# A change to a kernel

A Trainium2 kernel in raw Bass. Each change is traced through the code before it is run; then its result is given, and at the end why.

## The inputs

From the reference program:

~~~python
D_MODEL = 1024
BATCH = 1
SEQ = 256
DEPTH = 2
EPS = 1e-6
D_MIX = D_MODEL
LRU_WIDTH = D_MIX // 2
LRU_BLOCKS = 8
LRU_BLOCK_W = LRU_WIDTH // LRU_BLOCKS
LRU_C = 8.0
CONV_W = 4
N_HEADS = 8
QK_NOPE = 64
QK_ROPE = 32
V_HEAD = 64
Q_LORA = 256
KV_LORA = 128
ROPE_THETA = 10000.0
Q_BLOCK = 128
IN_SPLITS = (LRU_WIDTH, 2 * LRU_WIDTH, 2 * LRU_WIDTH + Q_LORA,
             2 * LRU_WIDTH + Q_LORA + KV_LORA)
IN_COLS = 2 * LRU_WIDTH + Q_LORA + KV_LORA + QK_ROPE
D_FF_DENSE = 2816
N_EXPERTS = 8
TOP_K = 2
D_FF_EXPERT = 1792
N_DENSE = (DEPTH + 1) // 2
N_MOE = DEPTH // 2
kernel_name = "hymba_rglru_mla_moe_trunk"
_drawn_inputs = setup_inputs
def setup_inputs(seed: int = 0) -> dict:
    key = jax.random.key(seed)
    ks = jax.random.split(key, 32)
    f32 = jnp.float32
    def nrm(k, shape, fan_in):
        return jax.random.normal(k, shape, f32) * (fan_in ** -0.5)
    def gain(k, shape):
        return 1.0 + 0.02 * jax.random.normal(k, shape, f32)
    def bias(k, shape):
        return 0.02 * jax.random.normal(k, shape, f32)
    u = jax.random.uniform(ks[10], (DEPTH, LRU_WIDTH), f32, minval=0.9, maxval=0.999)
    a0 = u ** (1.0 / LRU_C)
    lru_lambda = jnp.log(a0) - jnp.log1p(-a0)
    return {
        "x": jax.random.normal(ks[0], (BATCH, SEQ, D_MODEL), f32),
        "positions": jnp.broadcast_to(jnp.arange(SEQ, dtype=jnp.int32), (BATCH, SEQ)),
        "norm_mix": gain(ks[1], (DEPTH, D_MODEL)),
        "w_in": nrm(ks[2], (DEPTH, D_MODEL, IN_COLS), D_MODEL),
        "conv_w": nrm(ks[3], (DEPTH, CONV_W, LRU_WIDTH), CONV_W),
        "conv_b": bias(ks[4], (DEPTH, LRU_WIDTH)),
        "lru_wa": nrm(ks[5], (DEPTH, LRU_BLOCKS, LRU_BLOCK_W, LRU_BLOCK_W), LRU_BLOCK_W),
        "lru_ba": bias(ks[6], (DEPTH, LRU_BLOCKS, LRU_BLOCK_W)),
        "lru_wx": nrm(ks[7], (DEPTH, LRU_BLOCKS, LRU_BLOCK_W, LRU_BLOCK_W), LRU_BLOCK_W),
        "lru_bx": bias(ks[8], (DEPTH, LRU_BLOCKS, LRU_BLOCK_W)),
        "lru_lambda": lru_lambda,
        "q_norm": gain(ks[11], (DEPTH, Q_LORA)),
        "w_uq": nrm(ks[12], (DEPTH, Q_LORA, N_HEADS * (QK_NOPE + QK_ROPE)), Q_LORA),
        "kv_norm": gain(ks[13], (DEPTH, KV_LORA)),
        "w_ukv": nrm(ks[14], (DEPTH, KV_LORA, N_HEADS * (QK_NOPE + V_HEAD)), KV_LORA),
        "w_out": nrm(ks[15], (DEPTH, D_MIX, D_MODEL), D_MIX),
        "norm_ffn": gain(ks[16], (DEPTH, D_MODEL)),
        "dense_w_gate": nrm(ks[17], (N_DENSE, D_MODEL, D_FF_DENSE), D_MODEL),
        "dense_w_up": nrm(ks[18], (N_DENSE, D_MODEL, D_FF_DENSE), D_MODEL),
        "dense_w_down": nrm(ks[19], (N_DENSE, D_FF_DENSE, D_MODEL), D_FF_DENSE),
        "router_w": nrm(ks[20], (N_MOE, D_MODEL, N_EXPERTS), D_MODEL),
        "expert_w_gate": nrm(ks[21], (N_MOE, N_EXPERTS, D_MODEL, D_FF_EXPERT), D_MODEL),
        "expert_w_up": nrm(ks[22], (N_MOE, N_EXPERTS, D_MODEL, D_FF_EXPERT), D_MODEL),
        "expert_w_down": nrm(ks[23], (N_MOE, N_EXPERTS, D_FF_EXPERT, D_MODEL), D_FF_EXPERT),
        "norm_final": gain(ks[24], (D_MODEL,)),
    }
def setup_inputs(seed=0):
    import zlib
    import numpy as np
    out = dict(_drawn_inputs(seed))
    spreads = {}
    factors = {'lru_ba': 21.452, 'lru_bx': 8.0, 'q_norm': 5.045, 'kv_norm': 3.364, 'norm_final': 8.116}
    for name, (base, spread) in spreads.items():
        noise = np.random.default_rng([zlib.crc32(name.encode()), seed]).standard_normal(out[name].shape)
        drawn = base * np.exp(spread * noise) if base else spread * noise
        out[name] = __import__('jax').numpy.asarray(drawn.astype(out[name].dtype))
    for name, factor in factors.items():
        out[name] = (out[name] * factor).astype(out[name].dtype)
    return out
~~~

## The kernel

This version passes the check below. Parts that the changes do not touch are left out, as marked.

~~~python
import math
from contextlib import ExitStack
import numpy as np
import concourse.bass as bass
from concourse import mybir
P = 128
F32, F32R, I32, U32 = mybir.dt.float32, mybir.dt.float32r, mybir.dt.int32, mybir.dt.uint32
ALU = mybir.AluOpType
ACT = mybir.ActivationFunctionType
AX = mybir.AxisListType.X
EPS = 1e-6
CONV_W = 4
# ... lines 13 to 15 left out
HALF = QK_ROPE // 2
ROPE_THETA = 10000.0
TOP_K = 2
# ... lines 19 to 21 left out
CHUNK = 2048
FW = 256
MASKED = -1e30
def trunk(nc, x, positions, norm_mix, w_in, conv_w, conv_b, lru_wa, lru_ba, lru_wx, lru_bx,
          lru_lambda, q_norm, w_uq, kv_norm, w_ukv, w_out, norm_ffn, dense_w_gate, dense_w_up,
          dense_w_down, router_w, expert_w_gate, expert_w_up, expert_w_down, norm_final, out):
    DEPTH, D, IN_COLS = w_in.shape
    SEQ = x.shape[1]
    NB = SEQ // P
    KT = D // P
    LW = conv_w.shape[2]
    LT = LW // P
    QL, KVL = w_uq.shape[1], w_ukv.shape[1]
    CT = (QL + KVL) // P
    ZT = IN_COLS - 2 * LW
    E = expert_w_gate.shape[1]
# ... lines 38 to 43 stand in the diff
        order = []
        for s in range(units + 2):
            if s < units:
                order += [("gu", s, 0), ("gu", s, 1)]
# ... lines 48 to 50 left out
    DENSE_ORDER = ffn_order(DENSE_UNITS)
    EXPERT_ORDER = ffn_order(UNITS)
    FIRST = {("mix", 0): 0, ("dense", 0): MIX_CHUNKS,
             ("mix", 1): MIX_CHUNKS + len(DENSE_ORDER)}
    EXPERT0 = FIRST["mix", 1] + MIX_CHUNKS
    PER_JOB = len(EXPERT_ORDER)
    assert PER_JOB % RAW == 0 and PER_JOB % SPLIT == 0
    DENSE_U = DENSE_UNITS * NB
    SLOTS = 3
    ctx = ExitStack()
    with ctx:
        def sb(name, shape, dt=F32):
            return ctx.enter_context(nc.sbuf_tensor(name, shape, dt))
        def sem(name):
            return ctx.enter_context(nc.semaphore(name))
# ... lines 66 to 68 left out
        xs = sb("xs", [P, NB, D])
        xn = sb("xn", [P, NB, D])
        act_hi = sb("act_hi", [P, KT, SEQ], F32R)
        act_lo = sb("act_lo", [P, KT, SEQ], F32R)
        sm_hi = sb("sm_hi", [P, SLOTS, NB, FW], F32R)
# ... lines 74 to 83 stand in the diff
        ts = sb("ts", [P, LT, SEQ])
        kcat = sb("kcat", [P, NB, N_HEADS, QK])
        vv = sb("vv", [P, NB, N_HEADS, V_HEAD])
        cn = tr[:, 0:CT, :].rearrange("p t n -> p (t n)").rearrange("p (b n) -> p b n", b=NB)
        qcat = xn[:, :, 0:N_HEADS * QK].rearrange("p b (h d) -> p b h d", h=N_HEADS)
        qkT = sb("qkT", [QK, 2, 2 * SEQ])
        pr = sb("pr", [P, 2, 3 * P])
        pT = sb("pT", [P, 2, 3 * P])
        rope_a = ts[:, 0, :].rearrange("p (h d) -> p h d", h=N_HEADS)
# ... lines 93 to 98 stand in the diff
        prm = sb("prm", [P, 102])
        lru_c = sb("lru_c", [P, 3, DEPTH * LT])
        pos_i = sb("pos_i", [P, NB], I32)
# ... lines 102 to 104 left out
        turn = yg[:, 1, 0:2 * NB * HALF].rearrange("p (w b n) -> p w b n", w=2, b=NB)
# ... lines 106 to 115 left out
        nmx = sb("nmx", [P, 2, 2])
        rs = sb("rs", [P, 2, 2])
        ri = sb("ri", [P, 2, 2])
# ... lines 119 to 143 stand in the diff
        landed = [sem(f"landed{i}") for i in range(RAW)]
        hi_made, lo_made = sem("hi_made"), sem("lo_made")
        used = sem("used")
        x_in, rows_in, pos_in, rw_in, wout_s = sem("x_in"), sem("rows_in"), sem("pos_in"), sem("rw_in"), sem("stored")
        bd_in, grow_in = sem("bd_in"), sem("grow_in")
        bd_zero, consts = sem("bd_zero"), sem("consts")
        prm_t, prm_r = sem("prm_t"), sem("prm_r")
        lam_e, lru_r = sem("lam_e"), sem("lru_r")
        angle_r, trig_r = sem("angle_r"), sem("trig_r")
        ss_r, rstd_r, xn_a, xn_v = sem("ss_r"), sem("rstd_r"), sem("xn_a"), sem("xn_v")
        nT, nT_hi, nT_lo = sem("nT"), sem("nT_hi"), sem("nT_lo")
        xl_r, yg_r = sem("xl_r"), sem("yg_r")
        zss_r, zrstd_r, cn_r, kr_r, kr_c = sem("zss_r"), sem("zrstd_r"), sem("cn_r"), sem("kr_r"), sem("kr_c")
        cT, cT_hi, cT_lo = sem("cT"), sem("cT_hi"), sem("cT_lo")
        q_c, q_r, k_a, k_v = sem("q_c"), sem("q_r"), sem("k_a"), sem("k_v")
        xc_r, gate_p, gate_t = sem("xc_r"), sem("gate_p"), sem("gate_t")
        sq_r, gin_r, gth_r, gg_r, iw_r = sem("sq_r"), sem("gin_r"), sem("gth_r"), sem("gg_r"), sem("iw_r")
        lru_o, lru_hi, lru_lo = sem("lru_o"), sem("lru_hi"), sem("lru_lo")
        qkT_p, qkT_r, s_p, s_r, p_r, pn_r, pT_p, pT_r, o_p, o_hi, o_lo = (
            sem("qkT_p"), sem("qkT_r"), sem("s_p"), sem("s_r"), sem("p_r"), sem("pn_r"), sem("pT_p"),
            sem("pT_r"), sem("o_p"), sem("o_hi"), sem("o_lo"))
        mix_r = sem("mix_r")
        gu_p, sg_r, hid_r, hT_p, hT_hi, hT_lo = (
            sem("gu_p"), sem("sg_r"), sem("hid_r"), sem("hT_p"), sem("hT_hi"), sem("hT_lo"))
        y_r = sem("y_r")
# ... lines 169 to 178 stand in the diff
            n = [0]
            def step(*ins):
                n[0] += 1
                ins[-1].then_inc(s, 1)
                eng.wait_ge(s, n[0])
# ... lines 184 to 190 left out
        def nth(first, c, i=0):
            return first + c + i * PER_JOB
# ... lines 193 to 203 left out
        def load_ffn(eng, order, first, gate, up, down, i=0):
            g, u = by_tile(gate), by_tile(up)
            d = down.rearrange("(s p j) n -> s p (j n)", p=P, j=2)
            for c, (kind, s, k) in enumerate(order):
                r = raw[:, raw_slot(first, c), :]
                eng.wait_ge(lo_made, nth(first, c, i) - RAW + 1)
# ... lines 210 to 213 left out
                                      ).then_inc(landed[raw_slot(first, c)], 16)
                else:
# ... lines 216 to 224 stand in the diff
                if s >= 2:
                    chunk(c)
                    c += 1
                if s + 1 < units:
                    chunk(c)
                    c += 1
                if s >= 1:
                    turned(s - 1)
                if s + 1 < units:
# ... lines 234 to 239 stand in the diff
                    if b < nb - 1:
                        act.wait_ge(gu_p, s + 1)
                    else:
                        act.wait_ge(used, gu_done(s))
                    o = b if nb == 2 else s % 2
                    act.activation(sg[:, o, :], bank[4 + o][:, 0:FW], ACT.Silu).then_inc(sg_r, 1)
            def turned(s):
                for b in range(nb):
                    act.wait_ge(hT_p, u0 + nb * s + b + 1)
                    o = b if nb == 2 else s % 2
                    act.activation(sm_hi[:, s % SLOTS, b, :], bank[6 + o][:, 0:FW], ACT.Copy).then_inc(hT_hi, 1)
            return finish, turned
        def vec_unit_ops(dve, nb, u0):
            def finish(s):
                for b in range(nb):
                    dve.wait_ge(sg_r, u0 + nb * s + b + 1)
                    o = b if nb == 2 else s % 2
                    dve.tensor_tensor(hid[:, o, :], sg[:, o, :], bank[4 + o][:, FW:2 * FW], ALU.mult).then_inc(hid_r, 1)
            def turned(s):
                for b in range(nb):
                    dve.wait_ge(hT_hi, u0 + nb * s + b + 1)
                    o = b if nb == 2 else s % 2
                    dve.tensor_tensor(sm_lo[:, s % SLOTS, b, :], bank[6 + o][:, 0:FW],
                                      sm_hi[:, s % SLOTS, b, :].bitcast(F32), ALU.subtract).then_inc(hT_lo, 1)
            return finish, turned
        block = ctx.enter_context(nc.Block())
        @block.sync
        def _(sp):
# ... lines 268 to 283 left out
            def load_mix(l):
                first = FIRST["mix", l]
                for c, (wd, k, src) in enumerate(mix_sources(l)):
# ... lines 287 to 290 left out
                    for j in range(2):
                        ks, ns = ((slice(j * k // 2, (j + 1) * k // 2), slice(0, wd)) if k > 1 else
                                  (slice(0, 1), slice(j * wd // 2, (j + 1) * wd // 2)))
                        sp.dma_start(dst[:, ks, ns], src[:, ks, ns]).then_inc(landed[s], 16)
# ... lines 295 to 299 left out
            sp.wait_ge(bd_zero, 1)
            load_gates(0)
            load_mix(0)
            sp.wait_ge(gate_p, 1)
# ... lines 304 to 306 left out
            def job(i, e):
                load_ffn(sp, EXPERT_ORDER, EXPERT0, *(w[0, bass.ds(e, 1)].rearrange("o a b -> (o a) b")
                                                      for w in (expert_w_gate, expert_w_up, expert_w_down)), i=i)
# ... lines 310 to 318 stand in the diff
                sp.wait_ge(out_r, b + 1)
                sp.dma_start(out[0, b * P:(b + 1) * P, :], xn[:, b, :]).then_inc(wout_s, 16)
            sp.wait_ge(wout_s, 16 * NB)
        @block.gpsimd
        def _(pool):
# ... lines 324 to 330 left out
            pool.affine_select(out=ident[:], in_=ident[:], compare_op=ALU.not_equal, fill=1.0, base=0,
                               pattern=[[-1, P]], channel_multiplier=1)
# ... lines 333 to 336 left out
            pool.iota(i8[:], pattern=[[1, E]], base=0, channel_multiplier=0,
                      allow_small_or_imprecise_dtypes=True).then_inc(consts, 1)
# ... lines 339 to 342 left out
            for l in range(DEPTH):
# ... lines 344 to 359 left out
                pool.tensor_tensor(gg[:], gg[:], yg[:], ALU.mult).then_inc(gg_r, 1)
# ... lines 361 to 365 left out
            pool.wait_ge(lru_o, DEPTH)
            pool.dma_start(rw.rearrange("p (k e) -> p k e", k=KT), router_w[0].rearrange("(k p) e -> p k e", p=P)).then_inc(rw_in, 16)
            pool.dma_start(grow, norm_ffn[1].partition_broadcast(P)).then_inc(grow_in, 16)
            step(pool.memset(before, 1.0))
# ... lines 370 to 379 stand in the diff
        def _(act):
            step = stepper(act, a_ch)
            def hi(first, c, width=CHUNK, i=0):
                act.wait_ge(landed[raw_slot(first, c)], 32 * raw_turn(first, c, i))
                if isinstance(i, int) and i == 0 and first + c < SPLIT:
                    pass
                else:
                    act.wait_ge(used, nth(first, c, i) - SPLIT + 1)
                act.activation(w_hi[:, split_slot(first, c), 0:width], raw[:, raw_slot(first, c), 0:width],
                               ACT.Copy).then_inc(hi_made, 1)
# ... lines 390 to 395 left out
            def norm_split(k, gain0):
                for j in range(4):
                    act.wait_ge(nT, 4 * k + j + 1)
                    for t in range(2):
                        kt = 2 * j + t
                        ins = act.activation(act_hi[:, kt, :], bank[4 * (k % 2) + j][:, t * SEQ:(t + 1) * SEQ], ACT.Copy,
                                             scale=prm[:, gain0 + kt:gain0 + kt + 1])
# ... lines 403 to 410 left out
            for l in range(DEPTH):
# ... lines 412 to 458 left out
                for t in range(LT):
# ... lines 460 to 462 left out
                    ins = act.activation(tb[:, t, :], bank[4 + t // 2][:, (t % 2) * SEQ:(t % 2 + 1) * SEQ], ACT.Tanh,
                                         scale=0.5, bias=lru_c[:, 2, c:c + 1])
# ... lines 465 to 511 left out
                act.activation(act_hi[:, 0:LT, :], ts[:], ACT.Copy).then_inc(lru_hi, 1)
# ... lines 513 to 517 left out
                if l == 0:
                    f0 = FIRST["dense", 0]
# ... lines 520 to 555 stand in the diff
            step = stepper(dve, v_ch)
            def lo(first, c, width=CHUNK, i=0):
                s = split_slot(first, c)
                dve.wait_ge(hi_made, nth(first, c, i) + 1)
                dve.tensor_tensor(w_lo[:, s, 0:width], raw[:, raw_slot(first, c), 0:width],
                                  w_hi[:, s, 0:width].bitcast(F32), ALU.subtract).then_inc(lo_made, 1)
            def norm(k):
                dve.wait_ge(rstd_r, k + 1)
                dve.tensor_scalar(xn[:, 1, :], xs[:, 1, :], rstd[:, 1:2], None, ALU.mult).then_inc(xn_v, 1)
            def norm_split(k, gain0):
                for j in range(4):
                    dve.wait_ge(nT_hi, 4 * k + j + 1)
                    for t in range(2):
                        kt = 2 * j + t
# ... lines 570 to 612 left out
            for l in range(DEPTH):
# ... lines 614 to 728 left out
                dve.tensor_tensor(act_lo[:, 0:LT, :], ts[:], act_hi[:, 0:LT, :].bitcast(F32), ALU.subtract).then_inc(lru_lo, 1)
# ... lines 730 to 738 left out
                if l == 0:
                    f0 = FIRST["dense", 0]
# ... lines 741 to 747 stand in the diff
                            ins = dve.tensor_tensor(xs[:, b, 512 * j:512 * j + 512], xs[:, b, 512 * j:512 * j + 512], bank[2 * b + j][:], ALU.add)
                    ins.then_inc(y_r, 1)
# ... lines 750 to 755 stand in the diff
                ins = dve.max(top[:, b, :], lg[:, b, :])
            step(ins)
            dve.tensor_tensor(dif[:].unsqueeze(2), top[:, :, 0:1], top[:, :, 1:2], ALU.subtract).then_inc(lg_r, 1)
# ... lines 759 to 762 left out
            for b in range(NB):
                for k in range(TOP_K):
# ... lines 765 to 832 stand in the diff
            dve.wait_ge(xn_a, 2 * DEPTH + 1)
            for b in range(NB):
                dve.tensor_tensor(xn[:, b, :], xn[:, b, :], grow, ALU.mult).then_inc(out_r, 1)
        @block.tensor
        def _(pe):
            def chunk(first, c, i=0):
                pe.wait_ge(lo_made, nth(first, c, i) + 1)
                return split_slot(first, c)
# ... lines 841 to 844 left out
            def ffn_products(nb, units, order, first, u0, i):
                y0 = 0 if nb == 2 else 2
                def gate_up(s):
                    for b in range(nb):
                        if nb == 2 and s:
                            pe.wait_ge(hid_r, u0 + nb * (s - 1) + b + 1)
                        if nb == 1 and s != 1:
                            pe.wait_ge(hid_r, u0 + max(s - 1, 0))
                    for k in range(2):
                        c = order.index(("gu", s, k))
                        sl = chunk(first, c, i)
                        for b in range(nb):
                            o = bank[4 + (b if nb == 2 else s % 2)]
                            m = slice(b * P, (b + 1) * P)
                            for kk in range(4):
                                kt = 4 * k + kk
                                n = slice(kk * 2 * FW, (kk + 1) * 2 * FW)
                                ins = three(o[:], act_hi[:, kt, m], act_lo[:, kt, m], w_hi[:, sl, n], w_lo[:, sl, n],
                                            start=(kt == 0), stop=(kt == KT - 1))
                            if b == nb - 1:
                                ins.then_inc(used, 1)
                            elif k == 1:
                                ins.then_inc(gu_p, 1)
                def turn(s):
                    for b in range(nb):
                        u = u0 + nb * s + b
                        o = b if nb == 2 else s % 2
                        pe.wait_ge(hid_r, u + 1)
                        if nb == 2 and s:
                            pe.wait_ge(hT_lo, u - nb + 1)
                        if nb == 1 and s != 1:
                            pe.wait_ge(hT_lo, u0 + max(s - 1, 0))
                        h = hid[:, o, :].rearrange("p (n j) -> p j n", j=2)
                        for j in range(2):
                            ins = pe.transpose(bank[6 + o][:, j * P:(j + 1) * P], h[:, j, :], ident[:])
                        ins.then_inc(hT_p, 1)
                def down(s):
                    sl = chunk(first, order.index(("down", s, 0)), i)
                    for b in range(nb):
                        pe.wait_ge(hT_lo, u0 + nb * s + b + 1)
                        for j in range(2):
                            m = slice(j * P, (j + 1) * P)
                            for n in range(2):
                                w = slice(j * D + 512 * n, j * D + 512 * (n + 1))
                                ins = three(bank[y0 + 2 * b + n][:], sm_hi[:, s % SLOTS, b, m], sm_lo[:, s % SLOTS, b, m],
# ... lines 890 to 902 stand in the diff
                for kt in range(KT):
                    for b in range(NB):
                        c = (kt % 2) * SEQ + b * P
# ... lines 906 to 908 left out
            pe.wait_ge(consts, 1)
            pe.wait_ge(rows_in, 16 * 9)
            pe.transpose(bank[0][:, 0:102], rows, ident[0:102, 0:102]).then_inc(prm_t, 1)
            pe.wait_ge(prm_r, 1)
            for l in range(DEPTH):
# ... lines 914 to 916 left out
                for w in range(2):
                    for k in range(2):
# ... lines 919 to 922 left out
                        for kk in range(4):
                            kt = 4 * k + kk
# ... lines 925 to 930 left out
                for k in range(2):
# ... lines 932 to 934 left out
                    for kk in range(4):
                        kt = 4 * k + kk
# ... lines 937 to 1028 left out
                for c in range(4):
# ... lines 1030 to 1032 left out
                    for kk in range(2):
                        kt = 2 * c + kk
                        for b in range(NB):
                            for j in range(2):
                                m, n = slice(b * P, (b + 1) * P), slice(kk * D + 512 * j, kk * D + 512 * (j + 1))
                                ins = three(bank[2 * b + j][:], act_hi[:, kt, m], act_lo[:, kt, m], w_hi[:, s, n], w_lo[:, s, n],
                                            start=(kt == 0), stop=(kt == KT - 1))
                    ins.then_inc(used, 1)
# ... lines 1041 to 1047 stand in the diff
                for kt in range(KT):
                    ins = three(bank[0][:, b * E:(b + 1) * E], act_hi[:, kt, m], act_lo[:, kt, m], rw_hi[:, kt * E:(kt + 1) * E], rw_lo[:, kt * E:(kt + 1) * E],
                                start=(kt == 0), stop=(kt == KT - 1))
            ins.then_inc(lg_p, 1)
            pe.wait_ge(pick_r, 1)
            pe.wait_ge(consts, 2)
            pe.matmul(bank[1][:, 0:E], before, pick[:, 0, :], start=True, stop=True)
            pe.matmul(bank[1][:, E:2 * E], before, pick[:, 1, :], start=True, stop=False)
            pe.matmul(bank[1][:, E:2 * E], ones, pick[:, 0, :], start=False, stop=True)
# ... lines 1057 to 1089 stand in the diff
        'norm_final']
def kernel(**inputs):
    import concourse.bacc as _bacc
# ... lines 1093 to 1102 left out
~~~

## The check

Each version is built for the chip and then run in the instruction-level simulator with its race detector on. The run must end, and the outputs must be finite and agree with the reference within bounds. A version can fail by a data race, a semaphore race, a deadlock, NaN or inf, wrong values, a read of memory that it has not written, or a refusal by the build. The simulator fills memory that was never written with NaN and refuses most reads of bytes that still belong to an earlier tile.

## Change 1, to the kernel above

~~~diff
--- before.py
+++ after.py
@@ -38,6 +38,8 @@
     DENSE_UNITS = dense_w_gate.shape[2] // FW
     UNITS = expert_w_gate.shape[3] // FW
     SCALE = 1.0 / math.sqrt(QK)
+    MORE = (NB * P * TOP_K) // (P + 1)
+    JOBS = E + MORE
     assert NB == 2 and DEPTH == 2 and KT == 8 and LT == 4 and UNITS == 7 and SEQ == 256
     MIX_CHUNKS = 12
     def ffn_order(units):
@@ -74,10 +76,11 @@
         sm_lo = sb("sm_lo", [P, SLOTS, NB, FW], F32R)
         c_hi = sm_hi[:, :, 0, :]
         c_lo = sm_lo[:, :, 0, :]
-        xl = sb("xl", [P, LT, CONV_W - 1 + SEQ])
         xc = sb("xc", [P, LT, SEQ])
         yg = sb("yg", [P, LT, SEQ])
         gg = sb("gg", [P, LT, SEQ])
+        mixer_base = nc.sbuf_base
+        xl = sb("xl", [P, LT, CONV_W - 1 + SEQ])
         ta = sb("ta", [P, LT, SEQ])
         tb = sb("tb", [P, LT, SEQ])
         tr = sb("tr", [P, LT, SEQ])
@@ -93,6 +96,7 @@
         rope_b = ts[:, 1, :].rearrange("p (h d) -> p h d", h=N_HEADS)
         kr = sb("kr", [P, NB, QK_ROPE])
         gate_bd = sb("gate_bd", [P, 2, LT, P])
+        mixer_end = nc.sbuf_base
         ident = sb("ident", [P, P])
         mask = sb("mask", [P, 3 * P])
         rows = yg[0:102, 3, 0:P]
@@ -119,25 +123,34 @@
         grow = xc[:, :, :].rearrange("p t n -> p (t n)")
         sg = yg[:, 0:2, :]
         hid = yg[:, 2:4, :]
-        ysb = tr[:, :, :].rearrange("p t n -> p (t n)")
-        sel_s = ta[:, 0, :].rearrange("p (b n) -> p b n", b=NB)
-        sel_g = ta[:, 1, :].rearrange("p (b n) -> p b n", b=NB)
-        sel_t = ta[:, 2, :].rearrange("p (b n) -> p b n", b=NB)
+        expert_at = [mixer_base]
+        def over(name, shape, dt=F32R):
+            at = (expert_at[0] + 31) // 32 * 32
+            expert_at[0] = at + 4 * int(np.prod(shape[1:]))
+            assert expert_at[0] <= mixer_end
+            return nc.alloc_sbuf_tensor_at(name, shape, dt, offset=at)
+        xg_hi, xg_lo = over("xg_hi", [P, NB, D]), over("xg_lo", [P, NB, D])
+        y_hi, y_lo = over("y_hi", [P, D]), over("y_lo", [P, D])
+        sel = over("sel", [P, NB, P])
+        sel_t = over("sel_t", [P, NB, P])
+        xgain = over("xgain", [P, NB, D], F32)
+        wide = over("wide", [P, 2, MORE, NB, E], F32)
+        cur = over("cur", [P, 2, NB], F32)
+        ygate = over("ygate", [P, 1], F32)
         before = gg[:, 0, 0:P]
         ones = gg[:, 0, P:2 * P]
         slot = gg[:, 1, 0:P]
-        slot2 = gg[:, 1, P:2 * P]
         rw = gg[:, 3, 0:KT * E]
         rw_hi, rw_lo = (w[:, 0, 1, 0:KT * E] for w in (sm_hi, sm_lo))
         lg, top, topi, topf = (gg[:, 2, 16 * k:16 * k + 16].rearrange("p (b e) -> p b e", b=NB) for k in range(4))
         topi = topi.bitcast(U32)
         oh = gg[:, 2, 64:64 + 2 * NB * E].rearrange("p (k b e) -> p k b e", k=2, b=NB)
-        pick, gates, place = (gg[:, 3, 64 + 16 * k:80 + 16 * k].rearrange("p (b e) -> p b e", b=NB) for k in range(3))
+        pick = gg[:, 3, 64:80].rearrange("p (b e) -> p b e", b=NB)
+        gates, place = (gg[:, 3, 80 + NB * JOBS * k:80 + NB * JOBS * (k + 1)].rearrange("p (b e) -> p b e", b=NB) for k in range(2))
         i8 = sb("i8", [P, E])
         dif = sb("dif", [P, NB])
         tw = sb("tw", [P, 2, NB])
-        cur = sb("cur", [P, 2, NB])
-        jb = gg[0:1, 3, 128:128 + 4 * E].rearrange("p (k e) -> p k e", k=4)
+        jb = gg[:, 3, 160:160 + 8 * E].rearrange("p (k e) -> p k e", k=8)
         jf = sb("jf", [1, 4])
         jobs = sb("jobs", [1, 4], I32)
         bank = [ctx.enter_context(nc.psum_tensor(f"bank{i}", [P, 512], F32)) for i in range(8)]
@@ -169,10 +182,9 @@
         rw_h, rw_r, lg_p, lg_r, tw_r, pick_r, place_p, jobs_r, xg_r = (
             sem("rw_h"), sem("rw_r"), sem("lg_p"), sem("lg_r"), sem("tw_r"), sem("pick_r"),
             sem("place_p"), sem("jobs_r"), sem("xg_r"))
-        cur_r = sem("cur_r")
-        sel_r, xg_p, xg_hi, xg_lo, sT_p, sT_r, ye_r, sc_p, sc_r = (
-            sem("sel_r"), sem("xg_p"), sem("xg_hi"), sem("xg_lo"), sem("sT_p"), sem("sT_r"),
-            sem("ye_r"), sem("sc_p"), sem("sc_r"))
+        sel_r, xT_p, xT_hi, xT_lo, sT_p, sT_r, yg_hi, yg_lo, sc_p, sc_r, xg_h, xg_l, cur_r = (
+            sem("sel_r"), sem("xT_p"), sem("xT_hi"), sem("xT_lo"), sem("sT_p"), sem("sT_r"),
+            sem("yg_hi"), sem("yg_lo"), sem("sc_p"), sem("sc_r"), sem("xg_h"), sem("xg_l"), sem("cur_r"))
         out_r = sem("out_r")
         a_ch, v_ch, g_ch = sem("scalar_step"), sem("vector_step"), sem("pool_step")
         def stepper(eng, s):
@@ -216,9 +228,9 @@
                     for j in range(2):
                         h = slice(j * CHUNK // 2, (j + 1) * CHUNK // 2)
                         eng.dma_start(r[:, h], d[s][:, h]).then_inc(landed[raw_slot(first, c)], 16)
-        def ffn(ops, units, chunk, ahead):
+        def ffn(ops, units, chunk):
             finish, turned = ops
-            c = ahead
+            c = 2
             for s in range(units + 1):
                 if s >= 1:
                     finish(s - 1)
@@ -234,6 +246,37 @@
                     chunk(c)
                     c += 1
             chunk(c)
+        def job_start(ops, chunk, outputs, scattered):
+            finish, turned = ops
+            chunk(1)
+            outputs()
+            chunk(2)
+            chunk(3)
+            finish(0)
+            chunk(4)
+            chunk(5)
+            turned(0)
+            finish(1)
+            chunk(6)
+            scattered()
+        def job_rest(ops, chunk, matrix, gathered, next_chunk):
+            finish, turned = ops
+            chunk(7)
+            turned(1)
+            chunk(8)
+            for s in range(3, UNITS):
+                finish(s - 1)
+                chunk(3 * s)
+                chunk(3 * s + 1)
+                turned(s - 1)
+                if s == UNITS - 1:
+                    finish(s)
+                if s == 4:
+                    matrix()
+                chunk(3 * s + 2)
+            next_chunk()
+            turned(UNITS - 1)
+            gathered()
         def act_unit_ops(act, nb, u0, gu_done):
             def finish(s):
                 for b in range(nb):
@@ -310,9 +353,9 @@
             with sp.Fori(0, E) as i:
                 job(i, i)
             sp.wait_ge(jobs_r, 1)
-            more = sp.value_load(jobs[0:1, 0:1], min_val=0, max_val=3)
-            with sp.If(more > 0):
-                with sp.Fori(E, E + more) as i:
+            last = sp.value_load(jobs[0:1, 0:1], min_val=E - 1, max_val=E - 1 + MORE)
+            with sp.If(last > E - 1):
+                with sp.Fori(E, last + 1) as i:
                     e = sp.value_load(jobs[0:1, bass.ds(i - (E - 1), 1)], min_val=0, max_val=E - 1)
                     job(i, e)
             for b in range(NB):
@@ -370,10 +413,14 @@
             pool.affine_select(out=before, in_=before, compare_op=ALU.is_gt, fill=0.0, base=0,
                                pattern=[[1, P]], channel_multiplier=-1)
             pool.memset(ones, 1.0)
-            pool.iota(slot, pattern=[[1, P]], base=0, channel_multiplier=0, allow_small_or_imprecise_dtypes=True)
-            pool.iota(slot2, pattern=[[1, P]], base=P, channel_multiplier=0,
+            pool.iota(slot, pattern=[[1, P]], base=0, channel_multiplier=0,
                       allow_small_or_imprecise_dtypes=True).then_inc(consts, 1)
-            pool.wait_ge(xg_r, 1)
+            pool.wait_ge(xn_a, 2 * DEPTH)
+            pool.wait_ge(xn_v, 2 * DEPTH)
+            pool.wait_ge(grow_in, 16)
+            step(pool.tensor_tensor(xgain[:, 0, :], xn[:, 0, :], grow, ALU.mult))
+            step(pool.tensor_tensor(xgain[:, 1, :], xn[:, 1, :], grow, ALU.mult))
+            pool.nop().then_inc(xg_r, 1)
             pool.dma_start(grow, norm_final.partition_broadcast(P)).then_inc(grow_in, 16)
             rms(2 * DEPTH)
         @block.scalar
@@ -520,36 +567,53 @@
                     hi(f0, 0)
                     hi(f0, 1)
                     norm_split(1, 16)
-                    ffn(act_unit_ops(act, NB, 0, lambda s: nth(f0, DENSE_ORDER.index(("gu", s, 1))) + 1), DENSE_UNITS, lambda c: hi(f0, c), 2)
+                    ffn(act_unit_ops(act, NB, 0, lambda s: nth(f0, DENSE_ORDER.index(("gu", s, 1))) + 1), DENSE_UNITS, lambda c: hi(f0, c))
                 else:
                     act.wait_ge(rw_in, 16)
                     act.activation(rw_hi, rw, ACT.Copy).then_inc(rw_h, 1)
                     norm_split(3, 24)
+                    hi(EXPERT0, 0)
+                    hi(EXPERT0, 1)
+                    hi(EXPERT0, 2)
                     act.wait_ge(lg_r, 1)
                     act.activation(tw[:, 0, :], dif[:], ACT.Tanh, scale=0.5).then_inc(tw_r, 1)
-            def job(i):
-                hi(EXPERT0, 0, i=i)
-                hi(EXPERT0, 1, i=i)
-                act.wait_ge(xg_p, i + 1)
-                for j in range(2):
-                    ins = act.activation(act_hi[:, 4 * j:4 * j + 4, 0:P],
-                                         bank[j][:].rearrange("p (k n) -> p k n", k=4), ACT.Copy)
-                ins.then_inc(xg_hi, 1)
-                act.wait_ge(sT_p, i + 1)
-                act.activation(sel_t, bank[7][:, 0:NB * P].rearrange("p (b n) -> p b n", b=NB), ACT.Copy).then_inc(sT_r, 1)
-                ffn(act_unit_ops(act, 1, DENSE_U + UNITS * i, lambda s: nth(EXPERT0, EXPERT_ORDER.index(("gu", s, 1)), i) + 1), UNITS, lambda c: hi(EXPERT0, c, i=i), 2)
+                    act.wait_ge(xg_r, 1)
+                    act.activation(xg_hi[:], xgain[:], ACT.Copy).then_inc(xg_h, 1)
+            def unit_ops(j):
+                return act_unit_ops(act, 1, DENSE_U + UNITS * j,
+                                    lambda s: nth(EXPERT0, EXPERT_ORDER.index(("gu", s, 1)), j) + 1)
+            def gathered(j):
+                act.wait_ge(xT_p, j + 1)
+                for k in range(2):
+                    ins = act.activation(act_hi[:, 4 * k:4 * k + 4, 0:P],
+                                         bank[k][:].rearrange("p (k n) -> p k n", k=4), ACT.Copy)
+                ins.then_inc(xT_hi, 1)
+            def outputs(i):
                 act.wait_ge(used, nth(EXPERT0, PER_JOB, i))
-                for j in range(2):
-                    ins = act.activation(ysb[:, 512 * j:512 * j + 512], bank[2 + j][:], ACT.Copy)
-                ins.then_inc(ye_r, 1)
-            with act.Fori(0, E) as i:
-                job(i)
+                for k in range(2):
+                    ins = act.activation(y_hi[:, 512 * k:512 * k + 512], bank[2 + k][:], ACT.Copy, scale=ygate[:, 0:1])
+                ins.then_inc(yg_hi, 1)
+            def matrix(j):
+                act.wait_ge(sT_p, j + 1)
+                act.wait_ge(sc_p, j)
+                act.activation(ygate[:], bank[6][:, 2 * P:2 * P + 1], ACT.Copy)
+                act.activation(sel_t[:], bank[7][:, NB * P:2 * NB * P].rearrange("p (b n) -> p b n", b=NB),
+                               ACT.Copy).then_inc(sT_r, 1)
+            def job(i, more):
+                job_rest(unit_ops(i), lambda c: hi(EXPERT0, c, i=i), lambda: None,
+                         lambda: gathered(i + 1) if more else None,
+                         lambda: hi(EXPERT0, 0, i=i + 1) if more else None)
+                if more:
+                    job_start(unit_ops(i + 1), lambda c: hi(EXPERT0, c, i=i + 1), lambda: outputs(i), lambda: matrix(i + 1))
+            gathered(0)
+            job_start(unit_ops(0), lambda c: hi(EXPERT0, c) if c > 2 else None, lambda: None, lambda: matrix(0))
             act.wait_ge(jobs_r, 1)
-            more = act.value_load(jobs[0:1, 0:1], min_val=0, max_val=3)
-            with act.If(more > 0):
-                with act.Fori(E, E + more) as i:
-                    job(i)
-            act.wait_ge(sc_r, (E + more) * 4)
+            last = act.value_load(jobs[0:1, 0:1], min_val=E - 1, max_val=E - 1 + MORE)
+            with act.Fori(0, last) as i:
+                job(i, True)
+            job(last, False)
+            outputs(last)
+            act.wait_ge(sc_r, last + 1)
             norm(2 * DEPTH)
         @block.vector
         def _(dve):
@@ -741,7 +805,7 @@
                     lo(f0, 0)
                     lo(f0, 1)
                     norm_split(1, 16)
-                    ffn(vec_unit_ops(dve, NB, 0), DENSE_UNITS, lambda c: lo(f0, c), 2)
+                    ffn(vec_unit_ops(dve, NB, 0), DENSE_UNITS, lambda c: lo(f0, c))
                     dve.wait_ge(used, FIRST["mix", 1])
                     for b in range(NB):
                         for j in range(2):
@@ -750,6 +814,7 @@
             dve.wait_ge(rw_h, 1)
             dve.tensor_tensor(rw_lo, rw, rw_hi.bitcast(F32), ALU.subtract).then_inc(rw_r, 1)
             norm_split(3, 24)
+            lo(EXPERT0, 0)
             dve.wait_ge(lg_p, 1)
             step(dve.tensor_copy(lg, bank[0][:, 0:NB * E].rearrange("p (b e) -> p b e", b=NB)))
             for b in range(NB):
@@ -765,68 +830,97 @@
                     ins = dve.tensor_scalar(oh[:, k, b, :], i8[:], topf[:, b, k:k + 1], None, ALU.is_equal)
             step(ins)
             dve.tensor_tensor(pick, oh[:, 0], oh[:, 1], ALU.add).then_inc(pick_r, 1)
+            lo(EXPERT0, 1)
             dve.wait_ge(tw_r, 1)
             dve.tensor_scalar(tw[:, 1, :], tw[:, 0, :], -0.5, 0.5, ALU.mult, ALU.add).then_inc(tw_r, 1)
             dve.wait_ge(tw_r, 2)
             step(dve.tensor_scalar(tw[:, 0, :], tw[:, 0, :], 0.5, 0.5, ALU.mult, ALU.add))
             for b in range(NB):
-                ins = dve.tensor_scalar(gates[:, b, :], oh[:, 0, b, :], tw[:, 0, b:b + 1], None, ALU.mult)
+                ins = dve.tensor_scalar(gates[:, b, 0:E], oh[:, 0, b, :], tw[:, 0, b:b + 1], None, ALU.mult)
             step(ins)
             for b in range(NB):
-                ins = dve.scalar_tensor_tensor(out=gates[:, b, :], in0=oh[:, 1, b, :], scalar=tw[:, 1, b:b + 1], in1=gates[:, b, :],
+                ins = dve.scalar_tensor_tensor(out=gates[:, b, 0:E], in0=oh[:, 1, b, :], scalar=tw[:, 1, b:b + 1], in1=gates[:, b, 0:E],
                                                op0=ALU.mult, op1=ALU.add)
             step(ins)
+            lo(EXPERT0, 2)
             dve.wait_ge(place_p, 1)
-            step(dve.scalar_tensor_tensor(out=place, in0=bank[1][:, 0:NB * E].rearrange("p (b e) -> p b e", b=NB), scalar=1.0,
-                                          in1=pick, op0=ALU.add, op1=ALU.mult))
-            step(dve.tensor_scalar(place, place, -1.0, None, ALU.add))
-            over, upto, idx, hit = (jb[:, k, :] for k in range(4))
-            step(dve.tensor_scalar(over, bank[1][0:1, NB * E:(NB + 1) * E], P + 0.5, None, ALU.is_gt))
+            over, upto = (jb[:, k, :] for k in range(2))
+            dve.tensor_scalar(over, bank[1][:, NB * E:(NB + 1) * E], P + 0.5, None, ALU.is_gt)
+            step(dve.scalar_tensor_tensor(out=place[:, :, 0:E], in0=bank[1][:, 0:NB * E].rearrange("p (b e) -> p b e", b=NB),
+                                          scalar=1.0, in1=pick, op0=ALU.add, op1=ALU.mult))
+            step(dve.tensor_scalar(place[:, :, 0:E], place[:, :, 0:E], -1.0, None, ALU.add))
+            def matrix(j):
+                if not isinstance(j, int):
+                    dve.wait_ge(sT_p, j)
+                for b in range(NB):
+                    dve.tensor_copy(cur[:, 0, b:b + 1], place[:, b, bass.ds(j, 1)])
+                    ins = dve.tensor_copy(cur[:, 1, b:b + 1], gates[:, b, bass.ds(j, 1)])
+                ins.then_inc(cur_r, 1)
+                dve.wait_ge(cur_r, j + 1)
+                for b in range(NB):
+                    ins = dve.tensor_scalar(sel[:, b, :], slot, cur[:, 0, b:b + 1], None, ALU.is_equal)
+                ins.then_inc(sel_r, 1)
+            dve.wait_ge(consts, 2)
+            matrix(0)
+            dve.wait_ge(xg_h, 1)
+            dve.tensor_tensor(xg_lo[:], xgain[:], xg_hi[:].bitcast(F32), ALU.subtract).then_inc(xg_l, 1)
+            hit = [jb[:, 2 + j, :] for j in range(MORE)]
             step(dve.tensor_tensor_scan(upto, over, over, 0.0, ALU.add, ALU.max))
-            step(dve.memset(jf[:], 0.0))
-            step(dve.tensor_copy(jf[:, 0:1], upto[:, E - 1:E]))
-            for j in range(3):
-                step(dve.tensor_scalar(idx, upto, float(j + 1), None, ALU.is_equal))
-                step(dve.tensor_tensor(idx, idx, over, ALU.mult))
-                step(dve.tensor_tensor(hit, idx, i8[0:1, :], ALU.mult))
-                step(dve.tensor_reduce(jf[:, j + 1:j + 2], hit, AX, ALU.add))
+            for j in range(MORE):
+                ins = dve.scalar_tensor_tensor(out=hit[j], in0=upto, scalar=float(j + 1), in1=over, op0=ALU.is_equal, op1=ALU.mult)
+            step(ins)
+            dve.tensor_scalar(jf[:, 0:1], upto[0:1, E - 1:E], float(E - 1), None, ALU.add)
+            for j in range(MORE):
+                ins = dve.tensor_tensor(jb[0:1, 5 + j, :], hit[j][0:1], i8[0:1, :], ALU.mult)
+            step(ins)
+            step(dve.tensor_reduce(jf[:, 1:1 + MORE], jb[0:1, 5:5 + MORE, :], AX, ALU.add))
             dve.tensor_copy(jobs[:], jf[:]).then_inc(jobs_r, 1)
-            dve.wait_ge(grow_in, 16)
-            for b in range(NB):
-                ins = dve.tensor_tensor(xn[:, b, :], xn[:, b, :], grow, ALU.mult)
-            ins.then_inc(xg_r, 1)
-            def job(i, e, slots):
-                for b in range(NB):
-                    dve.tensor_copy(cur[:, 0, b:b + 1], place[:, b, bass.ds(e, 1)])
-                    ins = dve.tensor_copy(cur[:, 1, b:b + 1], gates[:, b, bass.ds(e, 1)])
-                ins.then_inc(cur_r, 1)
-                dve.wait_ge(cur_r, i + 1)
-                for b in range(NB):
-                    dve.tensor_scalar(sel_s[:, b, :], slots, cur[:, 0, b:b + 1], None, ALU.is_equal)
-                    ins = dve.tensor_scalar(sel_g[:, b, :], slots, cur[:, 0, b:b + 1], cur[:, 1, b:b + 1], ALU.is_equal, ALU.mult)
-                ins.then_inc(sel_r, 1)
-                lo(EXPERT0, 0, i=i)
-                lo(EXPERT0, 1, i=i)
-                dve.wait_ge(xg_hi, i + 1)
-                for j in range(2):
-                    a = slice(4 * j, 4 * j + 4)
-                    ins = dve.tensor_tensor(act_lo[:, a, 0:P], bank[j][:].rearrange("p (k n) -> p k n", k=4),
+            for j in range(MORE):
+                for b in range(NB):
+                    dve.scalar_tensor_tensor(out=wide[:, 0, j, b, :], in0=place[:, b, 0:E], scalar=1.0 - P, in1=hit[j], op0=ALU.add, op1=ALU.mult)
+                    ins = dve.tensor_tensor(wide[:, 1, j, b, :], gates[:, b, 0:E], hit[j], ALU.mult)
+            step(ins)
+            for j in range(MORE):
+                dve.tensor_reduce(place[:, :, E + j], wide[:, 0, j], AX, ALU.add)
+                ins = dve.tensor_reduce(gates[:, :, E + j], wide[:, 1, j], AX, ALU.add)
+            step(ins)
+            step(dve.tensor_scalar(place[:, :, E:E + MORE], place[:, :, E:E + MORE], -1.0, None, ALU.add))
+            def gathered(j):
+                dve.wait_ge(xT_hi, j + 1)
+                for k in range(2):
+                    a = slice(4 * k, 4 * k + 4)
+                    ins = dve.tensor_tensor(act_lo[:, a, 0:P], bank[k][:].rearrange("p (k n) -> p k n", k=4),
                                             act_hi[:, a, 0:P].bitcast(F32), ALU.subtract)
-                ins.then_inc(xg_lo, 1)
-                ffn(vec_unit_ops(dve, 1, DENSE_U + UNITS * i), UNITS, lambda c: lo(EXPERT0, c, i=i), 2)
-                for b in range(NB):
+                ins.then_inc(xT_lo, 1)
+            def outputs(i):
+                dve.wait_ge(yg_hi, i + 1)
+                for k in range(2):
+                    w = slice(512 * k, 512 * k + 512)
+                    ins = dve.scalar_tensor_tensor(out=y_lo[:, w], in0=bank[2 + k][:], scalar=ygate[:, 0:1],
+                                                   in1=y_hi[:, w].bitcast(F32), op0=ALU.mult, op1=ALU.subtract)
+                ins.then_inc(yg_lo, 1)
+            def add(i):
+                dve.wait_ge(sc_p, i + 1)
+                for b in (1, 0):
                     for j in range(2):
-                        dve.wait_ge(sc_p, 4 * i + 2 * b + j + 1)
-                        dve.tensor_tensor(xs[:, b, 512 * j:512 * j + 512], xs[:, b, 512 * j:512 * j + 512], bank[j][:],
-                                          ALU.add).then_inc(sc_r, 1)
-            dve.wait_ge(consts, 2)
-            with dve.Fori(0, E) as i:
-                job(i, i, slot)
-            more = dve.value_load(jobs[0:1, 0:1], min_val=0, max_val=3)
-            with dve.If(more > 0):
-                with dve.Fori(E, E + more) as i:
-                    e = dve.value_load(jobs[0:1, bass.ds(i - (E - 1), 1)], min_val=0, max_val=E - 1)
-                    job(i, e, slot2)
+                        ins = dve.tensor_tensor(xs[:, b, 512 * j:512 * j + 512], xs[:, b, 512 * j:512 * j + 512],
+                                                bank[2 * b + j][:], ALU.add)
+                ins.then_inc(sc_r, 1)
+            def job(i, more):
+                job_rest(vec_unit_ops(dve, 1, DENSE_U + UNITS * i), lambda c: lo(EXPERT0, c, i=i),
+                         lambda: matrix(i + 1) if more else None, lambda: gathered(i + 1) if more else None,
+                         lambda: lo(EXPERT0, 0, i=i + 1) if more else None)
+                if more:
+                    job_start(vec_unit_ops(dve, 1, DENSE_U + UNITS * (i + 1)), lambda c: lo(EXPERT0, c, i=i + 1),
+                              lambda: outputs(i), lambda: add(i))
+            gathered(0)
+            job_start(vec_unit_ops(dve, 1, DENSE_U), lambda c: lo(EXPERT0, c) if c > 2 else None, lambda: None, lambda: None)
+            last = dve.value_load(jobs[0:1, 0:1], min_val=E - 1, max_val=E - 1 + MORE)
+            with dve.Fori(0, last) as i:
+                job(i, True)
+            job(last, False)
+            outputs(last)
+            add(last)
             norm(2 * DEPTH)
             dve.wait_ge(grow_in, 32)
             dve.wait_ge(xn_v, 2 * DEPTH + 1)
@@ -890,13 +984,7 @@
                                             w_hi[:, sl, w], w_lo[:, sl, w], start=(s == 0 and j == 0),
                                             stop=(s == units - 1 and j == 1))
                     ins.then_inc(used, 1)
-                for s in range(units + 2):
-                    if s < units:
-                        gate_up(s)
-                    if 1 <= s <= units:
-                        turn(s - 1)
-                    if s >= 2:
-                        down(s - 2)
+                return gate_up, turn, down
             def norm_turn(k):
                 pe.wait_ge(xn_a, k + 1)
                 pe.wait_ge(xn_v, k + 1)
@@ -1041,7 +1129,14 @@
                 norm_turn(2 * l + 1)
                 pe.wait_ge(nT_lo, 8 * l + 8)
                 if l == 0:
-                    ffn_products(NB, DENSE_UNITS, DENSE_ORDER, FIRST["dense", 0], 0, 0)
+                    gate_up, turn, down = ffn_products(NB, DENSE_UNITS, DENSE_ORDER, FIRST["dense", 0], 0, 0)
+                    for s in range(DENSE_UNITS + 2):
+                        if s < DENSE_UNITS:
+                            gate_up(s)
+                        if 1 <= s <= DENSE_UNITS:
+                            turn(s - 1)
+                        if s >= 2:
+                            down(s - 2)
             pe.wait_ge(rw_r, 1)
             for b in range(NB):
                 m = slice(b * P, (b + 1) * P)
@@ -1057,33 +1152,63 @@
             for b in range(NB):
                 ins = pe.matmul(bank[1][:, 2 * E:3 * E], ones, pick[:, b, :], start=(b == 0), stop=(b == NB - 1))
             ins.then_inc(place_p, 1)
-            pe.wait_ge(xg_r, 1)
-            def job(i):
-                pe.wait_ge(sel_r, i + 1)
+            def products(j):
+                return ffn_products(1, UNITS, EXPERT_ORDER, EXPERT0, DENSE_U + UNITS * j, j)
+            def gather(j):
+                pe.wait_ge(sel_r, j + 1)
                 for kt in range(KT):
+                    f = slice(kt * P, (kt + 1) * P)
                     for b in range(NB):
-                        ins = pe.matmul(bank[kt // 4][:, (kt % 4) * P:(kt % 4 + 1) * P], xn[:, b, kt * P:(kt + 1) * P],
-                                        sel_s[:, b, :], start=(b == 0), stop=(b == NB - 1))
-                ins.then_inc(xg_p, 1)
-                for b in range(NB):
-                    ins = pe.transpose(bank[7][:, b * P:(b + 1) * P], sel_g[:, b, :], ident[:])
+                        for x_part in (xg_hi, xg_lo):
+                            ins = pe.matmul(bank[kt // 4][:, (kt % 4) * P:(kt % 4 + 1) * P], x_part[:, b, f], sel[:, b, :],
+                                            start=(b == 0 and x_part is xg_hi), stop=(b == NB - 1 and x_part is xg_lo))
+                ins.then_inc(xT_p, 1)
+            def scatter(i):
+                pe.wait_ge(yg_lo, i + 1)
+                for b in (1, 0):
+                    for j in range(2):
+                        w = slice(512 * j, 512 * (j + 1))
+                        pe.matmul(bank[2 * b + j][:], sel_t[:, b, :], y_lo[:, w], start=True, stop=False)
+                        ins = pe.matmul(bank[2 * b + j][:], sel_t[:, b, :], y_hi[:, w], start=False, stop=True)
+                ins.then_inc(sc_p, 1)
+            def job_begin(j):
+                gate_up, turn, down = products(j)
+                pe.wait_ge(xT_lo, j + 1)
+                gate_up(0)
+                gate_up(1)
+                for b in range(NB):
+                    pe.transpose(bank[7][:, (NB + b) * P:(NB + b + 1) * P], sel[:, b, :].bitcast(F32), ident[:])
+                for b in range(NB):
+                    ins = pe.matmul(bank[6][:, 2 * P:2 * P + 1], sel[:, b, :].bitcast(F32), cur[:, 1, b:b + 1],
+                                    start=(b == 0), stop=(b == NB - 1))
                 ins.then_inc(sT_p, 1)
-                pe.wait_ge(xg_lo, i + 1)
-                pe.wait_ge(sT_r, i + 1)
-                ffn_products(1, UNITS, EXPERT_ORDER, EXPERT0, DENSE_U + UNITS * i, i)
-                pe.wait_ge(ye_r, i + 1)
-                for b in range(NB):
-                    for j in range(2):
-                        if b:
-                            pe.wait_ge(sc_r, 4 * i + j + 1)
-                        pe.matmul(bank[j][:], sel_t[:, b, :], ysb[:, 512 * j:512 * (j + 1)], start=True, stop=True).then_inc(sc_p, 1)
-            with pe.Fori(0, E) as i:
-                job(i)
+                turn(0)
+            def job(i, more):
+                gate_up, turn, down = products(i)
+                for s in range(2, UNITS):
+                    gate_up(s)
+                    if s == 2:
+                        pe.wait_ge(sT_r, i + 1)
+                    turn(s - 1)
+                    if s == 2:
+                        pe.wait_ge(sc_r, i)
+                    down(s - 2)
+                if more:
+                    gather(i + 1)
+                turn(UNITS - 1)
+                down(UNITS - 2)
+                down(UNITS - 1)
+                if more:
+                    job_begin(i + 1)
+                scatter(i)
+            pe.wait_ge(xg_l, 1)
+            gather(0)
+            job_begin(0)
             pe.wait_ge(jobs_r, 1)
-            more = pe.value_load(jobs[0:1, 0:1], min_val=0, max_val=3)
-            with pe.If(more > 0):
-                with pe.Fori(E, E + more) as i:
-                    job(i)
+            last = pe.value_load(jobs[0:1, 0:1], min_val=E - 1, max_val=E - 1 + MORE)
+            with pe.Fori(0, last) as i:
+                job(i, True)
+            job(last, False)
 _INS = ['x', 'positions', 'norm_mix', 'w_in', 'conv_w', 'conv_b', 'lru_wa', 'lru_ba', 'lru_wx', 'lru_bx',
         'lru_lambda', 'q_norm', 'w_uq', 'kv_norm', 'w_ukv', 'w_out', 'norm_ffn', 'dense_w_gate',
         'dense_w_up', 'dense_w_down', 'router_w', 'expert_w_gate', 'expert_w_up', 'expert_w_down',
~~~

### Trace

1. Hunks in order.
- `MORE`, `JOBS` are added; `xl` moves below the new `mixer_base`, and `mixer_end` follows `gate_bd`.
- `over()` places xg_hi, xg_lo, y_hi, y_lo, sel, sel_t, xgain, wide, cur and ygate on mixer buffers. `gates`/`place` widen to 11 columns and `jb` to 128 partitions; `slot2` goes.
- Semaphores are renamed; xT_*, yg_*, xg_h and xg_l are new.
- `ffn` loses `ahead`; `job_start` and `job_rest` split a job.
- SP: `last` replaces `more`. Pool: writes xgain and increments xg_r.
- ACT and DVE: `gathered`, `outputs`, `matrix`, `add`, with loops to `last`.
- PE: `gather`, `scatter`, `job_begin`, `job`; banks 0-3 and the upper halves of banks 6 and 7.

2. Overlay size. MORE = 512 // 129 = 3 and JOBS = 11. New bytes per partition: 16384 (xg) + 8192 (y) + 2048 (sel, sel_t) + 8192 (xgain) + 384 (wide) + 16 (cur), padded, + 4 = 35236. The region holds xl 4144, ta/tb/tr/ts 16384, kcat 6144, vv 4096, qkT 4096, pr and pT 6144, kr 256, gate_bd 4096 = 45360. The assert holds. In gg row 3: rw 0-63, pick 64-79, gates 80-101, place 102-123, jb 160-223; none overlap, and 224 < 256.

3. Could overlay writes hit live mixer data? The first writer is Pool's xgain, over vv and qkT, after `pool.wait_ge(xn_a, 2 * DEPTH)` and `xn_v`. Norm k=3 follows the layer-1 residual, which follows the last attention product. DVE and ACT write sel, xg_hi and wide after their own norm_split(3). yg, gg and xc, which carry sg/hid, scratch and grow, were moved out of the region. Closed.

4. xgain chain. Both products are stepped, so each is complete before `pool.nop().then_inc(xg_r, 1)`; the PSUM page's warning that a nop increment is no completion signal is met by the step waits in front. The grow reload also follows those waits. ACT waits xg_r and writes xg_hi (xg_h); DVE waits xg_h and writes xg_lo (xg_l); PE waits xg_l before gather(0). Every byte has a writer before its reader.

5. Routing values. `place` ends as the 0-based rank, or -1. For an overflow job, wide = (place + 1 - 128)·hit; the sum minus 1 is place - 128, -129 when unpicked, or -1 when no expert hit. Only ranks 128..255 match slots 0..127. `jf[0]` = upto + 7, so last = 7 + extra, at most 10. jf columns 1-3 come from jb rows 5-7, so all four are written without the old memset. SP's index i - 7 runs 1..3. `hit`, `wide` and the reduces are separated by step. DVE's own value_load of jobs follows later stepped instructions. Closed.

6. Chunk order. EXPERT_ORDER is gu0: 0,1; gu1: 2,3; gu2: 4,5; d0: 6; then three per unit; d4: 18, d5: 19, d6: 20; 21 in all. job_start covers 1-6. job_rest covers 7, 8, then 9,10,11 up to 18,19,20, then next 0. Every index appears once, in order. For job 0, chunks 0-2 are done before the job (`c > 2`).

7. Deadlock? SPLIT is defined in left-out lines; it divides 21, so 3 is taken.
- hi(9) needs 7 used, i.e. down(0), which PE issues before gate_up(3).
- Job end: hi(0) of the next job needs chunk 18, used by down(4), before gather. turned(6) and gathered need turn(6) and gather, both issued. hi(1) needs down(5); outputs needs down(6), whose chunk 20 is split already.
- Job begin: gate_up(0) needs xT_lo and chunks 0,1; chunk 2 follows outputs; chunk 3 needs chunk 0 used. turn(0) needs hid from finish(0), reached after chunk 3. scatter(i) needs yg_lo = i+1, already passed. ACT's matrix needs sc_p = i+1, and DVE's add the same.
- job(i+1) waits sT_r and then sc_r = i+1, both reachable. No cycle appears.

8. Banks 0-3. gather(i+1) writes 0 and 1 while banks 2 and 3 collect down. Was add(i-1) finished reading? `pe.wait_ge(sc_r, i)` precedes down(0) and so the gather. scatter(i) overwrites 0 and 1 after `pe.wait_ge(xT_lo, j + 1)`, and 2 and 3 after yg_lo, which follows both outputs reads. Closed, including the last job, where scatter(last) has no gather before it.

9. Matrix buffers. sel(j) is rewritten after `dve.wait_ge(sT_p, j)`, so after the transposes and the gate product of j-1. sel_t and ygate are rewritten after `act.wait_ge(sc_p, j)`, which implies yg_lo and the end of the old scatter. y_hi is rewritten after `used` of job i completes, which PE reaches after scatter(i-1). sm slots: turned(6) uses slot 0, whose down(3) is done.

10. Banks 6 and 7. The gate column goes to `bank[6][:, 2 * P:2 * P + 1]` and the transposes to bank 7's upper half. Old readers are done, since down(6) waited hT_lo. Can turn(0) write bank 6 while ACT reads column 256? ACT's matrix comes after its own turned(0), which waits hT_p from turn(0); turn(1) and turn(2) wait sT_r. The first_mm flag clears bits, not data, so column 256 survives the transposes.

11. One question remains in bank 6: ACT reads ygate there while DVE may still read columns 0-255 for turned(0). ACT runs finish(1), hi(6) and waits sc_p after hT_hi; none of these names hT_lo of unit 0. The PSUM page counts read against read of two engines in one bank as a collision on hardware. Both accesses here are reads of disjoint columns. In time, ACT has a Silu and a 2048-element copy, gated by a DMA, between them, while DVE's turned(0) is next after lo(5). Whether the check counts such a pair is not shown. This stays open as a possible B.

12. Operands. Gather uses F32R with F32R; the transposes and the gate product use bitcast F32 with F32. Pool touches no PSUM. The y_lo instruction has one PSUM tensor input and an SBUF pointer scalar. sel is exactly 0/1, so hi + lo reproduces x and the gated y to split precision. These are legal and the values are sound.

13. Weighing: sizes, order, counts and values close. The riskiest accesses are the gate and transpose matrices sharing banks 6 and 7 with the turns, closed for writes by `pe.wait_ge(sT_r, i + 1)` and ACT's own order. The read/read pair in bank 6 is the only open point and depends on timing and on what the check counts. The forecast is that it passes.

Verdict before the run: it passes the check (chance of passing: 74 in 100).

### Result

The version failed with a data race.

~~~text
PsumBankConflict: PSUM bank conflict (core 0): DVE READ(bank6) and the earlier Activation READ(bank6) both use PSUM bank 6, partitions 0-31, and nothing orders them: the earlier instruction is Activation instruction #304 and engine DVE is only synchronized with Activation instructions through #301.
Prior Instruction I-1450 : ACT Activation wait:S[sc_p]>=0 out=[dt.float32@ygate_58_set:[[1, 128], [1, 1]]] in=[dt.float32@bank6_set+256:[[512, 128], [1, 1]], 0, 1, 0] func=ActivationFunctionType.Copy 
Current Instruction I-2593 : DVE TensorTensor wait:S[hT_hi]>=23 out=[dt.float32r@sm_lo_set:[[1536, 128], [1, 256]]] in=[dt.float32@bank6_set:[[512, 128], [1, 256]], dt.float32@sm_hi_set:[[1536, 128], [1, 256]]] op=AluOpType.subtract  update:S[hT_lo]++1
~~~

## Trying a fix

Step 11 found it: ACT's ygate copy reads `bank6_set+256` behind `sc_p>=0`, while DVE's turned(0) reads columns 0-255 behind `hT_hi>=23` (22 + 1). No ACT wait in between names that unit's hT_lo, so DVE knows only ACT #301, before #304.

~~~diff
--- before.py
+++ after.py
@@ -597,4 +597,5 @@
                 act.wait_ge(sT_p, j + 1)
                 act.wait_ge(sc_p, j)
+                act.wait_ge(hT_lo, DENSE_U + UNITS * j + 1)
                 act.activation(ygate[:], bank[6][:, 2 * P:2 * P + 1], ACT.Copy)
                 act.activation(sel_t[:], bank[7][:, NB * P:2 * NB * P].rearrange("p (b n) -> p b n", b=NB),
~~~

The new wait puts ACT's bank 6 read after DVE's turned(0), whose count is 23 for job 0 and grows by 7 per job. DVE needs only the hT_hi that ACT has already raised, so no cycle forms. The next hT_lo increment needs ACT's turned(1), after this wait. Bank 7's copy precedes turned(1) on ACT. The remaining risk is another fault hidden behind the first, in the loops or the overlay. Chance of passing: 84 in 100.

The patched version passed the check.

The run confirms that the pair is ordered and that no further fault shows; the patched version was not run on a chip. The try's "so DVE knows only ACT #301" joins two separate facts: DVE knows ACT through #301 because its own wait on `hT_hi` reaches no further, and ACT's missing wait on `hT_lo` leaves the pair unordered the other way round. The wait cures the fault: ACT's gate read now starts only after DVE's read of unit 0 in bank 6. It gives up the freedom of ACT's `matrix` to run beside DVE's `turned(0)`. The layout of banks 6 and 7 and the rest of the change stay. No other place needs the same wait.

## Why change 1 failed

The rule is the PSUM page's in the Trainium skill, and the check applies it: two engines may not use one bank × quadrant at once, reads against reads included, even in disjoint columns. The page measured such reads raising an error and mostly returning wrong data, so on a chip an overlap of the two could raise that error and spoil the values read; this kernel on a chip was not run.

Before the change bank 6 held no gate column. ACT's next read of the bank came after PE's next `turn` there, which had waited for DVE's `hT_lo`.

The trace in hindsight. Step 11 found the exact pair, then left it "open as a possible B", and step 13 forecast a pass over it. It leaned on timing: "DVE's turned(0) is next after lo(5)" while ACT still had a Silu and a copy to do. That is no order, and in the run ACT's gate read came first. It also said that whether the check counts such a pair "is not shown", although the step itself cited the page's rule; the run shows that the check counts it, as a data race. Having found that nothing ACT waits on names DVE's `hT_lo` of unit 0, the step had the failure in hand, and the wait that the patched version adds.

Against ACT's gate read in bank 6, step 10 asked only about PE's writes; that part holds. Step 3 says that `yg`, `gg` and `xc` "were moved out of the region"; the diff moves `xl` below them instead, and they stand outside the region as the step needs. Its `xgain` also covers the last bytes of `kcat`, which is dead by the same point. Step 7 takes 3 for `SPLIT`, which only its divisibility and the three early `hi` calls suggest; the finding does not rest on it. The byte sums of step 2 recount correctly.

To carry over. When a change puts a new value in spare columns of a PSUM bank, list every access to that bank, reads and writes, and require that semaphores, directly or through a chain, order each pair on different engines that touches the same 32-partition quadrant, two reads included; a gap of several instructions in the expected timing is not an order.
